# A change to a kernel

A Trainium2 kernel in raw Bass. Each change is traced through the code before it is run; then its result is given, and at the end why.

## The inputs

From the reference program:

~~~python
D_MODEL = 2048
BATCH = 1
SEQ = 256
DEPTH = 2
HEAD_DIM = 128
BLOCK = 128
WINDOW = 128
RMS_EPS = 1e-6
NEG_INF = -1e30
SWA_HEADS = 8
SWA_KV_HEADS = 2
SWA_WIDTH = SWA_HEADS * HEAD_DIM
SWA_KV_WIDTH = SWA_KV_HEADS * HEAD_DIM
MLA_HEADS = 4
MLA_NOPE_DIM = 128
MLA_ROPE_DIM = 64
MLA_V_DIM = 128
MLA_Q_RANK = 384
MLA_KV_RANK = 256
MLA_WIDTH = MLA_HEADS * MLA_V_DIM
ROPE_THETA = 10000.0
DIFF_HEADS = 4
DIFF_QK_DIM = 64
DIFF_V_DIM = 128
DIFF_QK_WIDTH = DIFF_HEADS * 2 * DIFF_QK_DIM
DIFF_WIDTH = DIFF_HEADS * DIFF_V_DIM
D_MIX = SWA_WIDTH + MLA_WIDTH + DIFF_WIDTH
SPLIT_SIZES = (SWA_WIDTH, SWA_KV_WIDTH, SWA_KV_WIDTH, SWA_WIDTH,
               MLA_Q_RANK, MLA_KV_RANK, MLA_ROPE_DIM, MLA_WIDTH,
               DIFF_QK_WIDTH, DIFF_QK_WIDTH, DIFF_WIDTH, DIFF_WIDTH)
SPLIT_OFFSETS = tuple(int(o) for o in np.cumsum(SPLIT_SIZES)[:-1])
D_IN = int(sum(SPLIT_SIZES))
DEPTH_2 = 1
H_A = 8
DH_A = 64
DILATED_PATTERNS = ((128, 1), (512, 4), (2048, 16))
H_C = 8
def setup_inputs(seed=0):
    out = dict(first_inputs(seed))
    for name, value in second_inputs(seed + 1).items():
        if name != "x":
            out[name + "_2"] = value
    return out
def setup_inputs(seed=0):
    import zlib
    import numpy as np
    out = dict(_drawn_inputs(seed))
    spreads = {}
    factors = {'norm_g': 3.264,
     'swa_sink': 59.488,
     'mla_q_norm': 8.0,
     'mla_kv_norm': 8.0,
     'diff_lambda': 3.19,
     'diff_subln': 5.437,
     'norm1_g_2': 7.158,
     'norm2_g_2': 5.288,
     'ada_b_2': 2.746,
     'dn_norm_g_2': 8.0,
     'attn_sinks_2': 49.472,
     'router_group_b_2': 38.617,
     'router_expert_b_2': 36.041,
     'final_norm_g_2': 20.987}
    for name, (base, spread) in spreads.items():
        noise = np.random.default_rng([zlib.crc32(name.encode()), seed]).standard_normal(out[name].shape)
        drawn = base * np.exp(spread * noise) if base else spread * noise
        out[name] = __import__('jax').numpy.asarray(drawn.astype(out[name].dtype))
    for name, factor in factors.items():
        out[name] = (out[name] * factor).astype(out[name].dtype)
    return out
~~~

## The kernel

This version passes the check below. Parts that the changes do not touch are left out, as marked.

~~~python
import math
from contextlib import ExitStack
import numpy as np
import concourse.bass as bass
from concourse import mybir
from concourse.alu_op_type import AluOpType as ALU
P = 128
S = 256
TT = S // P
D = 2048
KB = D // P
LAYERS = 2
U = 512
HALF = 8 * U
RING = 4
AQ, AK, AV, AG, CQ, CKV, KR, BG, DQ, DK, DV, DG, D_IN = 0, 1024, 1280, 1536, 2560, 2944, 3200, 3264, 3776, 4288, 4800, 5312, 5824
REST = D_IN - 11 * U
QR_K, KVR_K = 3, 2
UQ, UKV = 768, 1024
# ... lines 20 to 25 left out
SC128, SC64, SC192 = 128 ** -0.5, 64 ** -0.5, 192 ** -0.5
# ... lines 27 to 31 left out
C_ID, C_FREQ, C_SEL, C1 = 0, 128, 160, 161
class Parts:
    pass
class Tally:
    def __init__(self, base=0, first=0):
        self.base, self.n = base, first
    def next(self, by=1):
        self.n += by
# ... lines 40 to 52 stand in the diff
GAPS = [("gates", 0, 0)] + [(kind, t, n) for t in range(TT) for kind, n in
        [("expand", 0), ("gram", 0), ("first", 0)] + [(x, i) for i in range(1, 6) for x in ("x", "grow")] +
        [("apply", 0), ("qdec", 0)] + [(x, c) for c in (0, 1) for x in ("new", "state")]]
PAIRS2 = [("A", g) for g in range(4)] + [("C", g) for g in range(4)]
# ... lines 57 to 59 left out
def second_buffers(m):
# ... lines 61 to 67 left out
    qk = m.QK[:, :, :].rearrange("p k n -> p (k n)")
# ... lines 69 to 75 left out
    m.dt = [h4(m.PB[:, b, :, :].rearrange("p t n -> p (t n)")) for b in (0, 1)]
    m.sq2 = m.ring[:, 2, 0:2048].rearrange("p (t n) -> p t n", t=TT)
    m.g1 = m.ring[:, 2, 0:2048]
# ... lines 79 to 84 stand in the diff
def second_sync(m, sp):
    a, ring = m.a, m.ring
    load = 0
    w, wo = a["w_in_2"][0], a["w_out_2"][0]
    def half(src, width, j):
        nonlocal load
        sp.wait_ge(m.hu_used, LAYERS * PER["hu"] + RING + load - 1)
        sp.dma_start(ring[:, load % 2, 0:8 * width].rearrange("p (k n) -> p k n", k=8),
                     m.half_rows(src, j)).then_inc(m.w_in[load % 2], 16)
        load += 1
    for p, u in enumerate(ORDER2):
        hi = min((u + 1) * U, N_IN)
# ... lines 97 to 115 left out
    for dst, src in ((lev, a["cst2"][:, 0:4 * P]), (rq, a["cst2"][:, 4 * P:8 * P]), (m.ones, a["cst2"][:, 8 * P:9 * P]),
                     (m.dist[:, :, :].rearrange("p t n -> p (t n)"), a["rel_a"]),
                     (m.distm[:, :, :].rearrange("p t n -> p (t n)"), a["rel_c"]), (m.ada_part[:, :], a["cnt_a"]),
                     (m.cw_rows, a["dn_conv_w_2"][0].rearrange("j (b c) -> (j b) c", c=P)),
                     (m.sm2[:, 0:8], a["dn_a_log_2"].partition_broadcast(P)), (m.sm2[:, 8:16], a["dn_dt_bias_2"].partition_broadcast(P)),
                     (m.sm2[:, 16:24], a["attn_sinks_2"].partition_broadcast(P)), (m.sm2[:, 24:152], a["dn_norm_g_2"].partition_broadcast(P))):
        pool.dma_start(dst, src).then_inc(m.cst2_in, 16)
    n = LAYERS * PER["rin"]
    for _ in (0, 1):
# ... lines 125 to 129 left out
    for _ in range(1 + TT):
# ... lines 131 to 133 left out
def second_tensor(nc, m, pe):
    PROJ, HT, QK, Y, bank, ident = m.PROJ, m.HT, m.QK, m.Y, m.bank, m.ident
    mm = nc.tensor.matmul
    ta, td = Tally(LAYERS * PER["ta"], 1), Tally(LAYERS * PER["td"], 1)
    load = [Tally(LAYERS * 15 * 16) for _ in (0, 1)]
    pjc = LAYERS * PER["pja"]
    hu = 0
    def transposes(by_act, sources):
        t, ready, copied, ps = (ta, m.ta_ready, m.ta_copied, bank[6]) if by_act else (td, m.td_ready, m.td_copied, bank[7])
        pe.wait_ge(copied, t.now())
        for i, src in enumerate(sources):
            last = nc.tensor.transpose(ps[:, i * P:(i + 1) * P], src, ident)
        last.then_inc(ready, 1)
        t.next()
    def copied():
        pe.wait_ge(m.ta_copied, ta.now())
        pe.wait_ge(m.td_copied, td.now())
    def halves(v, width, gaps=()):
        nonlocal hu
        gaps = list(gaps)
        for j in (0, 1):
            pe.wait_ge(m.w_in[hu % 2], load[hu % 2].next(16))
            w = m.ring[:, hu % 2, 0:8 * width].rearrange("p (k n) -> p k n", k=8)
            for k in range(8):
                if k % 2 == 0 and gaps:
                    delta(*gaps.pop(0))
                for t in range(TT):
                    last = mm(bank[2 * (v % 2) + t][:, 0:width], HT[:, 8 * j + k, t * P:(t + 1) * P],
                              w[:, k, :], start=j == 0 and k == 0, stop=j == 1 and k == 7)
            last.then_inc(m.hu_used, 1)
            hu += 1
    stage = [0, 0]
    rec = 0
    def delta(kind, t, n):
# ... lines 168 to 174 left out
        if kind in ("new", "state"):
# ... lines 176 to 196 left out
        for b in (0, 1):
            A, B = bank[4 + 2 * b], bank[5 + 2 * b]
# ... lines 199 to 248 left out
    at = 0
    for p, u in enumerate(ORDER2):
        width = min(U, N_IN - u * U)
# ... lines 252 to 271 left out
    pe.wait_ge(m.pj_copied, pjc + len(ORDER2))
    cols = [A2Q, A2Q + 2 * P, A2K, A2K + 2 * P, C2Q, C2Q + 2 * P]
# ... lines 274 to 276 left out
    transposes(True, [m.ck4[:, t, i * P:(i + 1) * P] for i in (0, 1) for t in range(TT)])
    copied()
# ... lines 279 to 309 stand in the diff
        transposes(j % 2 == 0, [Y[:, t, (2 * j + b) * P:(2 * j + b + 1) * P] for b in (0, 1) for t in range(TT)])
    copied()
    for n in range(4):
        v = len(ORDER2) + n
        if n >= 2:
            pe.wait_ge(m.xo, 4 * LAYERS + n)
        else:
            pe.wait_ge(m.pj_copied, pjc + v - 1)
        halves(v, U)
def second_scalar(nc, m, act, ACT):
    A_ = nc.scalar.activation
    PROJ, bank, X, Y = m.PROJ, m.bank, m.X, m.Y
    ta = Tally(LAYERS * PER["ta"])
    def copy(dst, src):
        act.wait_ge(m.ta_ready, ta.next())
        A_(dst, src, ACT.Copy).then_inc(m.ta_copied, 1)
    act.wait_ge(m.xo, 4 * LAYERS + 1)
    for t in range(TT):
        last = A_(Y[:, t, :], X[:, t, :], ACT.Square, accum_out=m.ss[:, t:t + 1])
# ... lines 329 to 331 left out
        last = A_(Y[:, t, :], X[:, t, :], ACT.Square, accum_out=m.ss[:, t:t + 1])
# ... lines 333 to 337 left out
    at = 0
    b_ready = [0, 0]
    rec = 0
# ... lines 341 to 359 left out
    for p, u in enumerate(ORDER2):
        width = min(U, N_IN - u * U)
# ... lines 362 to 375 left out
        if p == 4:
            act.wait_ge(m.pj_copied, LAYERS * PER["pja"] + 5)
            A_(m.beta[:, :, :], PROJ[:, :, BB:BB + 8], ACT.Sigmoid).then_inc(m.beta_ready, 1)
            act.wait_ge(m.z_ready, 1)
            A_(m.ea[:, :], m.sm2[:, 0:8], ACT.Exp)
            A_(m.ez[:, :, :], m.nz[:, :, :], ACT.Exp).then_inc(m.ez_ready, 1)
            act.wait_ge(m.ez_ready, 1)
            A_(m.ez[:, :, :], m.ez[:, :, :], ACT.Ln, bias=1.0).then_inc(m.ez_ready, 1)
    for g in GAPS[at:]:
        delta(*g)
    HT = m.HT
# ... lines 387 to 405 stand in the diff
    V = nc.vector
    PROJ, bank, X, Y, HT = m.PROJ, m.bank, m.X, m.Y, m.HT
    steps = steps0
    td = Tally(LAYERS * PER["tdr"])
    def link(ins):
        nonlocal steps
        steps += 1
        ins.then_inc(m.dve_step, 1)
        dve.wait_ge(m.dve_step, steps)
    def copy(dst, src):
        dve.wait_ge(m.td_ready, td.next())
        V.tensor_copy(dst, src).then_inc(m.td_copied, 1)
# ... lines 418 to 424 left out
        last = V.scalar_tensor_tensor(X[:, t, :], X[:, t, :], m.rms[:, t:t + 1], m.fn, ALU.mult, ALU.mult)
# ... lines 426 to 430 left out
        last = V.scalar_tensor_tensor(Y[:, t, :], X[:, t, :], m.rms[:, t:t + 1], m.sc, ALU.mult, ALU.mult)
    link(last)
    for t in range(TT):
        last = V.tensor_tensor(Y[:, t, :], Y[:, t, :], m.sh, ALU.add)
# ... lines 435 to 440 left out
    rec = 0
# ... lines 442 to 447 left out
    def delta(kind, t, n):
# ... lines 449 to 459 left out
        if kind in ("new", "state"):
# ... lines 461 to 481 left out
        for b in (0, 1):
            A, B = bank[4 + 2 * b], bank[5 + 2 * b]
# ... lines 484 to 535 left out
    at = 0
# ... lines 537 to 589 left out
    for dst in (HT[:, 2:4, :], HT[:, 6:8, :], HT[:, 10:12, :]):
        copy(dst, bank[7][:, :])
    s_n, o_n = LAYERS * PER["s"], LAYERS * PER["o"]
    e_n = LAYERS * PER["e"]
    def normed(t):
        nonlocal rr
        o = Y[:, t, U:U + 1024].rearrange("p (h n) -> p h n", n=P)
        z = PROJ[:, t, BZ:BZ + 1024].rearrange("p (h n) -> p h n", n=P)
        sq_ = m.sqo.rearrange("p (h n) -> p h n", n=P)
        link(V.tensor_tensor(sq_, o, o, ALU.mult))
        link(V.tensor_reduce(m.rin16[:, 0:8], sq_, AX.X, ALU.add))
        V.tensor_scalar(m.rin16[:, 0:8], m.rin16[:, 0:8], 1.0 / P, EPS, ALU.mult, ALU.add).then_inc(m.rin_ready, 1)
        link(V.tensor_tensor(z, z, m.sm2[:, 24:152].unsqueeze(1).to_broadcast([P, 8, P]), ALU.mult))
        dve.wait_ge(m.rms_ready, LAYERS * PER["rout"] + 4 + t)
# ... lines 604 to 645 stand in the diff
    dve.wait_ge(m.rows_in, 16 * 5)
    for n in range(4):
        v = len(ORDER2) + n
        dve.wait_ge(m.hu_used, LAYERS * PER["hu"] + RING + 2 * (v + 1))
# ... lines 650 to 655 left out
        last.then_inc(m.xo, 1)
# ... lines 657 to 692 left out
    qk = m.QK[:, :, :].rearrange("p k n -> p (k n)")
    m.gn2, m.sc2, m.sh2 = qk[:, 0:D], qk[:, D:2 * D], flat[:, 2 * HALF:2 * HALF + D]
    at = 2 * HALF + D
# ... lines 696 to 704 left out
    pb = m.PB[:, :, :, :].rearrange("p a t n -> p (a t n)")
# ... lines 706 to 713 left out
    m.ps, m.gt = tile(cbf[:, 0:68], XR), tile(cbf[:, 72:140], XR)
# ... lines 715 to 722 left out
    for dst, src in ((m.gn2, a["norm2_g_2"]), (m.sc2, m.mod[:, 4 * D:5 * D]), (m.sh2, m.mod[:, 3 * D:4 * D]),
                     (m.rb[:, 0:4], a["router_group_b_2"]), (m.rb[:, 4:36], a["router_expert_b_2"])):
# ... lines 725 to 761 left out
    mm = nc.tensor.matmul
    bank, H = m.bank, m.Y
    ta, td = Tally(LAYERS * PER["ta"] + TA2, 1), Tally(LAYERS * PER["td"] + TD2, 1)
    pe.wait_ge(m.h2_ready, 1)
    for j in range(8):
        t, ready, cop, ps = (ta, m.ta_ready, m.ta_copied, bank[6]) if j % 2 == 0 else (td, m.td_ready, m.td_copied, bank[7])
# ... lines 768 to 801 left out
        ps = bank[2 + (tx.n - 1) % 2]
# ... lines 803 to 870 left out
    A_ = nc.scalar.activation
    X, Y, bank = m.X, m.Y, m.bank
    act.wait_ge(m.xo, 4 * LAYERS + 1 + 4)
    for t in range(TT):
        last = A_(Y[:, t, :], X[:, t, :], ACT.Square, accum_out=m.ss[:, t:t + 1])
# ... lines 876 to 914 left out
        last = A_(Y[:, t, :], X[:, t, :], ACT.Square, accum_out=m.ss[:, t:t + 1])
    last.then_inc(m.sq_ready, 1)
def moe_vector(nc, m, dve, AX, steps0):
    V = nc.vector
    X, Y, bank = m.X, m.Y, m.bank
    steps = steps0
    def link(ins):
        nonlocal steps
        steps += 1
        ins.then_inc(m.dve_step, 1)
        dve.wait_ge(m.dve_step, steps)
# ... lines 926 to 932 left out
        last = V.scalar_tensor_tensor(Y[:, t, :], X[:, t, :], m.rms[:, t:t + 1], m.sc2, ALU.mult, ALU.mult)
    link(last)
    for t in range(TT):
        last = V.tensor_tensor(Y[:, t, :], Y[:, t, :], m.sh2, ALU.add)
# ... lines 937 to 943 left out
    both = lambda at, n: m.cst3[:, at:at + n].unsqueeze(1).to_broadcast([P, TT, n])
# ... lines 945 to 987 left out
        last = V.tensor_scalar(m.cmax[:, i:i + 1], m.cmax[:, 0:1], float(SLOTS * i), None, ALU.is_gt)
# ... lines 989 to 1023 left out
        last = V.tensor_tensor(m.acc[:, t, :], m.acc[:, t, :], m.g2, ALU.mult)
    link(last)
    for t in range(TT):
        last = V.tensor_tensor(X[:, t, :], X[:, t, :], m.acc[:, t, :], ALU.add)
# ... lines 1028 to 1042 left out
def program(nc, ctx, a, out):
    f32, i32 = mybir.dt.float32, mybir.dt.int32
    ACT = mybir.ActivationFunctionType
    AX = mybir.AxisListType
    def sb(name, shape, dt=f32):
# ... lines 1048 to 1059 stand in the diff
    small_all = sb("small_all", [P, LAYERS * SMALL])
    cur = sb("small_cur", [P, SMALL])
# ... lines 1062 to 1067 left out
    ada_part = sb("ada_part", [P, U])
    ada_row = sb("ada_row", [1, U])
    ada_b = sb("ada_b_row", [1, U])
    ropeq = sb("rope_q", [P, TT, 4, 64])
    ropet = sb("rope_tmp", [P, TT, 4, 32])
    kr2 = sb("rope_k", [P, TT, 2, 64])
# ... lines 1074 to 1076 left out
    rin = sb("rms_in", [P, 8])
    rms = sb("rms_out", [P, 8])
    half = sb("minus_half", [P, 8])
    mx = sb("row_max", [P, 2, TT])
    mm = sb("row_max_scaled", [P, 2, TT])
    nm = sb("row_max_neg", [P, 2, TT])
    den = sb("row_sum", [P, 2, TT])
    es = sb("sink_exp", [P, 2, TT])
    rec = sb("row_rec", [P, 2, TT])
    lam = sb("lam", [P, 4])
# ... lines 1087 to 1094 stand in the diff
    h_ready, pj_ready, pj_copied, xo = (sem(n) for n in ("h_ready", "sums_ready", "proj_copied", "x_added"))
    ta_ready, ta_copied, td_ready, td_copied = (sem(n) for n in ("ta_ready", "ta_copied", "td_ready", "td_copied"))
    s_ready, s_used, m_ready, e_ready, c_ready = (
        sem(n) for n in ("scores_ready", "scores_used", "max_ready", "exp_ready", "diff_ready"))
    o_ready, o_used, sq_ready, rin_ready, rms_ready, row_ready = (
        sem(n) for n in ("o_ready", "y_ready", "squares_ready", "rms_in_ready", "rms_ready", "ada_row_ready"))
    cn_ready, rope_ready, lam_in, lam_ready, cur_ready = (
        sem(n) for n in ("c_normed", "rope_ready", "lam_in", "lam_exp", "small_cur_ready"))
    dve_step, act_step = sem("dve_step"), sem("act_step")
    m = Parts()
    m.a, m.ring, m.X, m.HT, m.PROJ, m.Y, m.QK, m.PB, m.PT, m.dist = (
        a, ring, X, HT, PROJ, Y, QK, PB, PT, dist)
    m.distm, m.cb, m.ada_part, m.ropeq, m.ropet, m.kr2, m.ss, m.rin, m.rms, m.half = (
        distm, cb, ada_part, ropeq, ropet, kr2, ss, rin, rms, half)
    m.mx, m.mm, m.nm, m.den, m.es, m.rec, m.bank, m.ident, m.w_in, m.hu_used = (
        mx, mm, nm, den, es, rec, bank, ident, w_in, hu_used)
    m.xo, m.mod_out, m.h_ready, m.pj_copied, m.ta_ready, m.ta_copied, m.td_ready, m.td_copied, m.s_ready, m.s_used = (
        xo, mod_out, h_ready, pj_copied, ta_ready, ta_copied, td_ready, td_copied, s_ready, s_used)
    m.m_ready, m.e_ready, m.c_ready, m.o_ready, m.o_used, m.sq_ready, m.rin_ready, m.rms_ready, m.dve_step, m.half_ready = (
        m_ready, e_ready, c_ready, o_ready, o_used, sq_ready, rin_ready, rms_ready, dve_step, half_ready)
    m.beta, m.g, m.z, m.nz, m.ez, m.gsum, m.egc, m.beg = (
        sb(n, [P, TT, 8]) for n in ("beta", "g_log", "z", "minus_abs_z", "exp_z", "g_sum", "g_sum_exp", "beta_g"))
    m.gl, m.egl = (sb(n, [P, TT, 8, 2]) for n in ("g_last", "g_last_exp"))
    m.ea, m.kd, m.sm2, m.cwt = sb("exp_a", [P, 8]), sb("key_decay", [P, 8]), sb("small2", [P, 152]), sb("conv_w_t", [P, 64])
# ... lines 1119 to 1124 left out
        sem(n) for n in ("rows2_in", "rows3_in", "h2_ready", "router_ready", "selected", "moe_start", "rounds_ready", "one_hot_gated",
                         "one_hot", "gather_ready", "gather_copied", "scatter_added", "scatter_ready", "down_copied", "down_ready",
                         "hidden_ready", "silu_ready", "gates_moved", "moe_done", "group_diff", "router_exp", "expert_diff",
                         "places_ready", "x_final", "out_ready", "stored"))
# ... lines 1129 to 1144 left out
    def slot(i):
        return ring[:, i % RING, :]
# ... lines 1147 to 1150 left out
    def heads(group):
        kind, g = group[0], int(group[1])
        return [(kind, g, c) for c in (0, 1)] if kind == "D" else [(kind, 2 * g + c, None) for c in (0, 1)]
# ... lines 1154 to 1232 left out
    def _(pe):
# ... lines 1234 to 1236 left out
        with pe.Fori(0, LAYERS) as l:
# ... lines 1238 to 1242 left out
            def transposes(by_act, sources):
                t, ready, copied, ps = (ta, ta_ready, ta_copied, psTA) if by_act else (td, td_ready, td_copied, psTD)
                pe.wait_ge(copied, t.now())
                for i, src in enumerate(sources):
                    last = nc.tensor.transpose(ps[:, i * P:(i + 1) * P], src, ident)
                last.then_inc(ready, 1)
                t.next()
            def copied():
                pe.wait_ge(ta_copied, ta.now())
                pe.wait_ge(td_copied, td.now())
            def proj(v, lhs, width, chunk, blocks, signal, by=1):
                for k in range(blocks):
                    for t in range(TT):
# ... lines 1256 to 1267 stand in the diff
                    last.then_inc(hu_used, 1)
                    hu += 1
            def scores(kind, h, comp):
                pe.wait_ge(s_used, s.now())
                s.next()
                copied()
                for t in range(TT):
                    out = psS[:, t * S:(t + 1) * S]
                    tok = slice(t * P, (t + 1) * P)
                    if kind == "M":
                        q = slice(64 * (h % 2), 64 * (h % 2) + 64)
                        nc.tensor.matmul(out, QK[:, 5 + h, tok], QK[:, 9 + h, :], start=True, stop=False)
                        last = nc.tensor.matmul(out, QK[q, 13 + h // 2, tok], QK[q, 15, :], start=False, stop=True)
                    elif kind == "D":
                        q = slice(64 * comp, 64 * comp + 64)
                        last = nc.tensor.matmul(out, QK[q, h, tok], QK[q, 4 + h, :], start=True, stop=True)
                    else:
# ... lines 1285 to 1375 stand in the diff
                    w = slot(hu).rearrange("p (k n) -> p k n", k=8)
                    for k in range(8):
                        g = k % 4
                        last = nc.tensor.matmul(psTD[32 * g:32 * g + 32, :], cb[:, 8 * j + k, :], w[:, k, :],
                                                start=j == 0 and k < 4, stop=j == 1 and k >= 4)
# ... lines 1381 to 1394 stand in the diff
            copied()
# ... lines 1396 to 1402 stand in the diff
        second_tensor(nc, m, pe)
        moe_tensor(nc, m, pe)
    @block.scalar
    def _(act):
        A_ = nc.scalar.activation
        steps = 0
        act.sem_inc(ta_copied, 1)
# ... lines 1410 to 1415 left out
        with act.Fori(0, LAYERS) as l:
# ... lines 1417 to 1421 left out
            def copy(dst, src):
                act.wait_ge(ta_ready, ta.next())
                A_(dst, src, ACT.Copy).then_inc(ta_copied, 1)
# ... lines 1425 to 1504 left out
            for p, u in enumerate(ORDER):
# ... lines 1506 to 1520 left out
                act.dma_start(mod[0:1, bass.ds(l * 12 * U + p * U, U)], ada_row[:, :]).then_inc(mod_out, 16)
# ... lines 1522 to 1531 stand in the diff
    @block.vector
    def _(dve):
        V = nc.vector
        steps = 0
        base = 0
        def link(ins):
            nonlocal steps
            steps += 1
            ins.then_inc(dve_step, 1)
            dve.wait_ge(dve_step, base + steps)
# ... lines 1542 to 1574 left out
        with dve.Fori(0, LAYERS) as l:
# ... lines 1576 to 1582 left out
            def copy(dst, src):
                dve.wait_ge(td_ready, l * PER["tdr"] + tdr.next())
                V.tensor_copy(dst, src).then_inc(td_copied, 1)
# ... lines 1586 to 1618 left out
            def step(kind, arg):
# ... lines 1620 to 1688 left out
                elif kind == "out":
                    dve.wait_ge(pj_copied, pjc.base + v)
                    for i, (k, h, _) in enumerate(heads(arg)):
# ... lines 1692 to 1696 left out
                        gate, to = (BG, 1024) if k == "M" else (AG, 0)
                        for t in range(TT):
                            at = t * P
                            last = V.scalar_tensor_tensor(Y[:, t, to + h * P:to + (h + 1) * P], psO[:, at:at + P], rec[:, i, t:t + 1],
                                                          PROJ[:, t, gate + h * P:gate + (h + 1) * P], ALU.mult, ALU.mult)
                        last.then_inc(o_used, 1)
            td_c.next(4)
# ... lines 1704 to 1714 stand in the diff
                td_c.next()
                dve.wait_ge(td_ready, l * PER["tdr"] + tdr.next())
                dve.wait_ge(row_b, l * 12 * 16 + (p + 1) * 16)
                if p > 0:
                    dve.wait_ge(mod_out, l * 12 * 16 + p * 16)
# ... lines 1720 to 1729 stand in the diff
                    x = X[:, t, n * U:(n + 1) * U]
# ... lines 1731 to 1736 stand in the diff
def host_constants():
# ... lines 1738 to 1758 left out
~~~

## The check

Each version is built for the chip and then run in the instruction-level simulator with its race detector on. The run must end, and the outputs must be finite and agree with the reference within bounds. A version can fail by a data race, a semaphore race, a deadlock, NaN or inf, wrong values, a read of memory that it has not written, or a refusal by the build. The simulator fills memory that was never written with NaN and refuses most reads of bytes that still belong to an earlier tile.

## Change 1, to the kernel above

~~~diff
--- before.py
+++ after.py
@@ -40,13 +40,14 @@
         return self.base + self.n
     def now(self):
         return self.base + self.n
-PER = dict(hu=56, pj=4, ta=32, td=42, tdr=30, pja=16, xo=4, s=20, m=20, e=20, c=4, o=16, q=6, rin=6, rout=6, dve=73)
+PER = dict(hu=56, pj=4, ta=32, td=42, tdr=30, pja=16, xo=4, s=20, m=20, e=20, c=4, o=16, q=6, rin=6, rout=6, dve=77)
 TASKS = {1: [("mla_norm", 0)], 2: [("mla_up", 0)], 3: [("mla_rope", 0)], 4: [("soft", "M0")],
          5: [("out", "M0"), ("soft", "M1")], 6: [("out", "M1"), ("prep_d", 0), ("soft", "D0")],
-         7: [("out", "D0"), ("soft", "D1")], 8: [("out", "D1"), ("soft", "D2")],
-         9: [("out", "D2"), ("soft", "D3"), ("prep_w", 0)], 10: [("out", "D3"), ("soft", "W0")],
-         11: [("out", "W0"), ("prep_w", 1), ("soft", "W1")],
-         12: [("out", "W1"), ("soft", "W2"), ("out", "W2"), ("soft", "W3"), ("out", "W3")]}
+         7: [("out", "D0"), ("soft", "D1"), ("out", "D1"), ("soft", "D2")],
+         8: [("out", "D2"), ("soft", "D3"), ("out", "D3"), ("prep_w", 0), ("soft", "W0")],
+         9: [("out", "W0"), ("soft", "W1")], 10: [("out", "W1"), ("prep_w", 1), ("soft", "W2")],
+         11: [("out", "W2"), ("soft", "W3")], 12: [("out", "W3")]}
+DIRECT = (1, 2, 11)
 K_LEV, K_U, K_NEG, K_ONE = 0, 6 * P, 7 * P, 8 * P
 ORDER2 = (3, 4, 5, 6, 9, 0, 1, 2, 10, 7, 8)
 PIECES = 8
@@ -79,6 +80,10 @@
     m.fn, m.gn = m.PROJ[:, 0, 0:D], m.PROJ[:, 0, D:2 * D]
     m.sc, m.sh = m.PROJ[:, 1, 0:D], m.PROJ[:, 1, D:2 * D]
     m.cw_rows = m.kr2[:, :, :, :].rearrange("p t h n -> p (t h n)")[0:64, 0:P]
+    m.pbs = [m.PB[:, :, :, :], qk[:, 0:1024].rearrange("p (a t n) -> p a t n", a=2, t=TT)]
+    m.pts = [m.PT[:, :, :, :], qk[:, 1024:1536].rearrange("p (a b c) -> p a b c", a=TT, b=TT)]
+    m.stats = [(m.mx, m.mm, m.nm, m.den, m.es, m.rec),
+               [qk[:, 1536 + 4 * i:1540 + 4 * i].rearrange("p (a t) -> p a t", a=2) for i in range(6)]]
     m.ck4 = m.PT[:, :, :, :].rearrange("p a b c -> p a (b c)")
     m.tmp = m.ring[:, 3, 0:2 * U].rearrange("p (t n) -> p t n", t=TT)
     m.sqo = m.ring[:, 3, 2 * U:4 * U]
@@ -279,31 +284,45 @@
     s_n, o_n, e_n = LAYERS * PER["s"], LAYERS * PER["o"], LAYERS * PER["e"]
     def scores(kind, h):
         nonlocal s_n
-        pe.wait_ge(m.s_used, s_n + 1)
+        pe.wait_ge(m.s_used, s_n)
         q = slice(64 * (h % 2), 64 * (h % 2) + 64)
         qb, kb = (h // 2, 4 + h // 2) if kind == "A" else (8 + h // 2, 12 + h // 4)
         for t in range(TT):
-            last = mm(bank[4][:, t * S:(t + 1) * S], HT[q, qb, t * P:(t + 1) * P], HT[q, kb, :], start=True, stop=True)
+            last = mm(bank[(4, 3)[h % 2]][:, t * S:(t + 1) * S], HT[q, qb, t * P:(t + 1) * P], HT[q, kb, :], start=True, stop=True)
         last.then_inc(m.s_ready, 1)
         s_n += 1
-    def out(kind, h, i):
-        nonlocal o_n, e_n
+    def flip(kind, h, n):
+        nonlocal e_n
         e_n += 1
+        i = h % 2
         pe.wait_ge(m.c_ready if kind == "A" else m.e_ready, (LAYERS * PER["c"] + h + 1) if kind == "A" else e_n)
-        transposes(True, [m.PB[:, i, qt, kt * P:(kt + 1) * P] for kt in range(TT) for qt in range(TT)])
-        pe.wait_ge(m.o_used, o_n + 1)
-        pe.wait_ge(m.ta_copied, ta.now())
+        pe.wait_ge(m.ta_copied, ta.now() - 1)
+        for k, (kt, qt) in enumerate([(kt, qt) for kt in range(TT) for qt in range(TT)]):
+            last = nc.tensor.transpose(bank[(6, 1)[i]][:, k * P:(k + 1) * P], m.pbs[n % 2][:, i, qt, kt * P:(kt + 1) * P], ident)
+        last.then_inc(m.ta_ready, 1)
+        ta.next()
+    def out(kind, h):
+        nonlocal o_n
+        i = h % 2
+        pe.wait_ge(m.o_used, o_n)
+        pe.wait_ge(m.ta_copied, ta.now() - 1 + i)
         v = A2V + h * 64 if kind == "A" else C2V + (h // 4) * 64
         for t in range(TT):
             for kt in range(TT):
-                last = mm(bank[5][:, t * P:t * P + 64], m.PT[:, kt, t, :], PROJ[:, kt, v:v + 64], start=kt == 0, stop=kt == TT - 1)
+                last = mm(bank[(5, 2)[i]][:, t * P:t * P + 64], m.pts[i][:, kt, t, :], PROJ[:, kt, v:v + 64], start=kt == 0, stop=kt == TT - 1)
         last.then_inc(m.o_ready, 1)
         o_n += 1
-    for n, (kind, g) in enumerate(PAIRS2):
-        for i in (0, 1):
-            scores(kind, 2 * g + i)
-        for i in (0, 1):
-            out(kind, 2 * g + i, i)
+    for n in range(len(PAIRS2) + 1):
+        if n < len(PAIRS2):
+            for i in (0, 1):
+                scores(PAIRS2[n][0], 2 * PAIRS2[n][1] + i)
+        if n:
+            kind, g = PAIRS2[n - 1]
+            for i in (0, 1):
+                flip(kind, 2 * g + i, n - 1)
+            for i in (0, 1):
+                out(kind, 2 * g + i)
+    pe.wait_ge(m.ta_copied, ta.now())
     pe.wait_ge(m.o_used, o_n + 1)
     pe.wait_ge(m.on_done, TT)
     for j in range(8):
@@ -387,19 +406,24 @@
     for dst in (HT[:, 0:2, :], HT[:, 4:6, :], HT[:, 8:10, :], HT[:, 12:14, :]):
         copy(dst, bank[6][:, :])
     m_n, e_n = LAYERS * PER["m"], 0
-    for kind, g in PAIRS2:
-        for i in (0, 1):
-            h = 2 * g + i
-            m_n += 1
-            act.wait_ge(m.m_ready, m_n)
-            if kind == "C":
-                A_(m.es[:, i, :], m.mm[:, i, :], ACT.Exp, bias=m.sm2[:, 16 + h:17 + h], scale=-1.0)
-            for t in range(TT):
-                kw = {} if kind == "A" else {"accum_out": m.den[:, i, t:t + 1]}
-                last = A_(m.PB[:, i, t, :], m.PB[:, i, t, :], ACT.Exp, bias=m.nm[:, i, t:t + 1], scale=SC64, **kw)
-            last.then_inc(m.e_ready, 1)
-        for i in (0, 1):
-            copy(m.PT[:, :, :, :], bank[6][:, :])
+    for n in range(len(PAIRS2) + 1):
+        if n < len(PAIRS2):
+            kind, g = PAIRS2[n]
+            _, mm_, nm, den, es, _ = m.stats[n % 2]
+            for i in (0, 1):
+                h = 2 * g + i
+                m_n += 1
+                act.wait_ge(m.m_ready, m_n)
+                if kind == "C":
+                    A_(es[:, i, :], mm_[:, i, :], ACT.Exp, bias=m.sm2[:, 16 + h:17 + h], scale=-1.0)
+                for t in range(TT):
+                    kw = {} if kind == "A" else {"accum_out": den[:, i, t:t + 1]}
+                    x = m.pbs[n % 2][:, i, t, :]
+                    last = A_(x, x, ACT.Exp, bias=nm[:, i, t:t + 1], scale=SC64, **kw)
+                last.then_inc(m.e_ready, 1)
+        if n:
+            for i in (0, 1):
+                copy(m.pts[i], bank[(6, 1)[i]][:, :])
     for j in range(0, 8, 2):
         copy(HT[:, 2 * j:2 * j + 2, :], bank[6][:, :])
 def second_vector(nc, m, dve, AX, steps0):
@@ -604,42 +628,53 @@
         link(V.tensor_tensor(o, o, m.rms16[:, 0:8].unsqueeze(2).to_broadcast([P, 8, P]), ALU.mult))
         V.tensor_tensor(o, o, z, ALU.mult).then_inc(m.on_done, 1)
     dve.wait_ge(m.oc_done, 2 * TT)
-    for n, (kind, g) in enumerate(PAIRS2):
+    def soft(n):
+        nonlocal s_n
+        kind, g = PAIRS2[n]
+        mx, mm_, nm, _, _, _ = m.stats[n % 2]
         for i in (0, 1):
             h = 2 * g + i
             s_n += 1
             dve.wait_ge(m.s_ready, s_n)
-            pb, ps = m.PB[:, i, :, :], bank[4][:, :].rearrange("p (t n) -> p t n", t=TT)
+            pb, ps = m.pbs[n % 2][:, i, :, :], bank[(4, 3)[i]][:, :].rearrange("p (t n) -> p t n", t=TT)
             V.scalar_tensor_tensor(pb, m.rel[kind], -SLOPES8[h] / SC64, ps, ALU.mult, ALU.add).then_inc(m.s_used, 1)
             dve.wait_ge(m.s_used, s_n + 1)
-            link(V.tensor_reduce(m.mx[:, i, :], pb, AX.X, ALU.max))
+            link(V.tensor_reduce(mx[:, i, :], pb, AX.X, ALU.max))
             if kind == "C":
-                link(V.tensor_scalar(m.mm[:, i, :], m.mx[:, i, :], SC64, m.sm2[:, 16 + h:17 + h], ALU.mult, ALU.max))
-                last = V.tensor_scalar(m.nm[:, i, :], m.mm[:, i, :], -1.0, None, ALU.mult)
+                link(V.tensor_scalar(mm_[:, i, :], mx[:, i, :], SC64, m.sm2[:, 16 + h:17 + h], ALU.mult, ALU.max))
+                last = V.tensor_scalar(nm[:, i, :], mm_[:, i, :], -1.0, None, ALU.mult)
             else:
-                last = V.tensor_scalar(m.nm[:, i, :], m.mx[:, i, :], -SC64, None, ALU.mult)
+                last = V.tensor_scalar(nm[:, i, :], mx[:, i, :], -SC64, None, ALU.mult)
             last.then_inc(m.m_ready, 1)
-        if n < TT:
-            normed(n)
+    for n in range(len(PAIRS2) + 1):
+        if n < len(PAIRS2):
+            soft(n)
+        if n in (1, 3):
+            normed(n // 2)
+        if n == 0:
+            continue
+        kind, g = PAIRS2[n - 1]
+        _, _, _, den, es, rec_ = m.stats[(n - 1) % 2]
         for i in (0, 1):
             h = 2 * g + i
             e_n += 1
             dve.wait_ge(m.e_ready, e_n)
             if kind == "A":
-                pb = m.PB[:, i, :, :]
+                pb = m.pbs[(n - 1) % 2][:, i, :, :]
                 for t in range(TT):
                     last = V.scalar_tensor_tensor(pb[:, t, :], pb[:, t, :], 1.0, m.cnt[:, t, :], ALU.mult, ALU.mult,
-                                                  accum_out=m.den[:, i, t:t + 1])
+                                                  accum_out=den[:, i, t:t + 1])
                 last.then_inc(m.c_ready, 1)
                 dve.wait_ge(m.c_ready, LAYERS * PER["c"] + h + 1)
             else:
-                link(V.tensor_tensor(m.den[:, i, :], m.den[:, i, :], m.es[:, i, :], ALU.add))
-            link(V.reciprocal(m.rec[:, i, :], m.den[:, i, :]))
+                link(V.tensor_tensor(den[:, i, :], den[:, i, :], es[:, i, :], ALU.add))
+            link(V.reciprocal(rec_[:, i, :], den[:, i, :]))
+        for i in (0, 1):
             o_n += 1
             dve.wait_ge(m.o_ready, o_n)
-            to = (0 if kind == "A" else 1536) + h * 64
+            to = (0 if kind == "A" else 1536) + (2 * g + i) * 64
             for t in range(TT):
-                last = V.tensor_scalar(Y[:, t, to:to + 64], bank[5][:, t * P:t * P + 64], m.rec[:, i, t:t + 1], None, ALU.mult)
+                last = V.tensor_scalar(Y[:, t, to:to + 64], bank[(5, 2)[i]][:, t * P:t * P + 64], rec_[:, i, t:t + 1], None, ALU.mult)
             last.then_inc(m.o_used, 1)
     for j in range(1, 8, 2):
         copy(HT[:, 2 * j:2 * j + 2, :], bank[7][:, :])
@@ -1048,12 +1083,16 @@
         return ctx.enter_context(nc.sbuf_tensor(name, shape, dt))
     def sem(name):
         return ctx.enter_context(nc.semaphore(name))
-    ring = sb("weight_ring", [P, RING, HALF])
+    def both(name, shape):
+        with nc.sbuf_tensor(name, shape, f32) as whole:
+            pass
+        return whole, sb(name + "_parts", shape, mybir.dt.float32r)
+    ring, ring_r = both("weight_ring", [P, RING, HALF])
     X = sb("x_res", [P, TT, D])
-    HT = sb("h_t", [P, KB, S])
-    PROJ = sb("proj", [P, TT, D_IN])
+    HT, HT_r = both("h_t", [P, KB, S])
+    PROJ, PROJ_r = both("proj", [P, TT, D_IN])
     Y = sb("y", [P, TT, D])
-    QK = sb("qk_t", [P, 16, S])
+    QK, QK_r = both("qk_t", [P, 16, S])
     PB = sb("p_buf", [P, 2, TT, S])
     PT = sb("p_t", [P, TT, TT, P])
     cst = sb("cst", [P, C1])
@@ -1087,8 +1126,12 @@
     bank = [ctx.enter_context(nc.psum_tensor(f"bank{i}", [P, U], f32)) for i in range(8)]
     psS, psO, psTA, psTD = bank[4], bank[5], bank[6], bank[7]
     ident = cst[:, C_ID:C_ID + P]
+    y_hi, y_lo = HT_r, QK_r
+    w_at = (D_IN - 4 * U, 0)
+    w_hi, w_hi_f = ([x[:, :, at:at + 4 * U].rearrange("p t (k n) -> p t k n", k=4) for at in w_at] for x in (PROJ_r, PROJ))
     w_in = [sem(f"weights_in{i}") for i in range(RING)]
     loading = sem("first_columns_loading")
+    w_hi_ready, w_lo_ready, y_hi_ready = (sem(n) for n in ("weights_rounded", "weights_remainder", "y_rounded"))
     hu_used = sem("half_unit_used")
     in_x, in_small, in_pos, half_ready, cb_ready, angles_ready, setup_a, row_b, mod_out = (
         sem(n) for n in ("x_in", "small_in", "pos_in", "half_ready", "c_bcast_ready", "angles_ready", "setup_a", "ada_b_in", "mod_out"))
@@ -1256,12 +1299,18 @@
                         last = nc.tensor.matmul(bank[2 * (v % 2) + t][:, 0:width], lhs[:, k, t * P:(t + 1) * P],
                                                 chunk(k), start=k == 0, stop=k == blocks - 1)
                 last.then_inc(signal, by)
-            def halves(v):
+            def halves(v, steps):
                 nonlocal hu
+                total, at, queue = sum(x for x, _ in steps) + 1, 0, []
+                for x, do in steps:
+                    at += x
+                    queue.append((16 * at // total, do))
                 for j in (0, 1):
                     pe.wait_ge(w_in[hu % RING], load[hu % RING].next(16))
                     w = slot(hu).rearrange("p (k n) -> p k n", k=8)
                     for k in range(8):
+                        while queue and queue[0][0] <= 8 * j + k:
+                            queue.pop(0)[1]()
                         for t in range(TT):
                             last = nc.tensor.matmul(bank[2 * (v % 2) + t][:, :], HT[:, 8 * j + k, t * P:(t + 1) * P],
                                                     w[:, k, :], start=j == 0 and k == 0, stop=j == 1 and k == 7)
@@ -1285,91 +1334,124 @@
                         last = nc.tensor.matmul(out, QK[:, 8 + h if h < 4 else h - 4, tok], QK[:, 12 + h // 4, :],
                                                 start=True, stop=True)
                 last.then_inc(s_ready, 1)
-            def weighted(pb, value):
+            def flip(pb):
                 transposes(True, [PB[:, pb, qt, kt * P:(kt + 1) * P] for kt in range(TT) for qt in range(TT)])
+            def weighted(value):
                 pe.wait_ge(o_used, o.now())
-                ob = psO
                 o.next()
                 pe.wait_ge(ta_copied, ta.now())
                 for t in range(TT):
                     for kt in range(TT):
-                        last = nc.tensor.matmul(ob[:, t * P:(t + 1) * P], PT[:, kt, t, :], value(kt),
+                        last = nc.tensor.matmul(psO[:, t * P:(t + 1) * P], PT[:, kt, t, :], value(kt),
                                                 start=kt == 0, stop=kt == TT - 1)
                 last.then_inc(o_ready, 1)
-            def step(kind, arg):
+            def mla_up():
+                copied()
+                for n, (lo, hi) in enumerate(((0, 512), (512, 768))):
+                    if n == 0:
+                        pe.wait_ge(pj_copied, pjc.base + 2)
+                    else:
+                        pe.wait_ge(pj_copied, pjc.base + 3)
+                    proj(3 + n, QK[:, 0:3, :], hi - lo, lambda k: uq[:, k, lo:hi], QR_K, pj_ready)
+                for n in range(2):
+                    pe.wait_ge(pj_copied, pjc.base + 4 + n)
+                    proj(5 + n, QK[:, 3:5, :], U, lambda k: ukv[k][:, n * U:(n + 1) * U], KVR_K,
+                         hu_used if n else pj_ready, 2 if n else 1)
+            def flip_ready(arg, i):
+                if arg[0] == "D":
+                    pe.wait_ge(c_ready, c.next())
+                elif i == 0:
+                    pe.wait_ge(e_ready, e_of[arg] - 1)
+                else:
+                    pe.wait_ge(e_ready, e_of[arg])
+                flip(i)
+            def begin(arg, *h):
+                if arg not in e_of:
+                    e_of[arg] = e.next(2)
+                scores(*h)
+            def rope_queries():
+                pe.wait_ge(rope_ready, l + 1)
+                transposes(True, [ropeq[:, t, 2 * i:2 * i + 2, :] for i in (0, 1) for t in range(TT)])
+            def evacuated(v, do):
+                pe.wait_ge(pj_copied, pjc.base + v)
+                do()
+            def pieces(kind, arg, v):
                 if kind == "mla_norm":
                     pe.wait_ge(cn_ready, l + 1)
                     cq = lambda b, t: PROJ[:, t, CQ + b * P:CQ + (b + 1) * P]
-                    for b in ((0, 1), (2, 3), (4,)):
-                        transposes(False, [cq(i, t) for i in b for t in range(TT)])
-                elif kind == "mla_up":
-                    copied()
-                    for n, (lo, hi) in enumerate(((0, 512), (512, 768))):
-                        if n == 0:
-                            pe.wait_ge(pj_copied, pjc.base + 2)
-                        else:
-                            pe.wait_ge(pj_copied, pjc.base + 3)
-                        proj(3 + n, QK[:, 0:3, :], hi - lo, lambda k: uq[:, k, lo:hi], QR_K, pj_ready)
-                    for n in range(2):
-                        pe.wait_ge(pj_copied, pjc.base + 4 + n)
-                        proj(5 + n, QK[:, 3:5, :], U, lambda k: ukv[k][:, n * U:(n + 1) * U], KVR_K,
-                             hu_used if n else pj_ready, 2 if n else 1)
-                elif kind == "mla_rope":
-                    pe.wait_ge(pj_copied, pjc.base + 8)
-                    for h in (0, 2):
-                        transposes(h == 0, [mlaq[:, t, (h + i) * 192:(h + i) * 192 + P] for i in (0, 1) for t in range(TT)])
-                    for h in (0, 2):
-                        transposes(h == 0, [mlakv[:, t, (h + i) * S:(h + i) * S + P] for i in (0, 1) for t in range(TT)])
-                    pe.wait_ge(rope_ready, l + 1)
-                    transposes(True, [ropeq[:, t, 2 * i:2 * i + 2, :] for i in (0, 1) for t in range(TT)])
-                    transposes(False, [kr2[:, t, :, :] for t in range(TT)])
-                elif kind == "prep_d":
-                    for i, at in enumerate((DQ, DQ + 2 * P, DK, DK + 2 * P)):
-                        transposes(i % 2 == 0, [PROJ[:, t, at + b * P:at + (b + 1) * P] for b in (0, 1) for t in range(TT)])
-                elif kind == "prep_w":
-                    for i, at in enumerate(((AQ, AQ + 2 * P, AK), (AQ + 4 * P, AQ + 6 * P))[arg]):
-                        transposes(i % 2 == 0, [PROJ[:, t, at + b * P:at + (b + 1) * P] for b in (0, 1) for t in range(TT)])
-                elif kind == "soft":
-                    for h in heads(arg):
-                        scores(*h)
-                elif kind == "out":
-                    if arg[0] == "D":
-                        h = int(arg[1])
-                        pe.wait_ge(c_ready, c.next())
-                        weighted(0, lambda kt: PROJ[:, kt, DV + h * P:DV + (h + 1) * P])
-                    else:
-                        for i, (k, h, _) in enumerate(heads(arg)):
-                            if i == 0:
-                                pe.wait_ge(e_ready, e_of[arg] - 1)
-                            else:
-                                pe.wait_ge(e_ready, e_of[arg])
-                            at = AG + h * S + P if k == "M" else AV + (h // 4) * P
-                            weighted(i, lambda kt: PROJ[:, kt, at:at + P])
+                    return [(1, lambda b=b: transposes(False, [cq(i, t) for i in b for t in range(TT)])) for b in ((0, 1), (2, 3), (4,))]
+                if kind == "mla_up":
+                    return [(1, mla_up)]
+                if kind == "mla_rope":
+                    out = []
+                    for x, width in ((mlaq, 192), (mlakv, S)):
+                        for h in (0, 2):
+                            out.append((1, lambda h=h, x=x, width=width: evacuated(8, lambda: transposes(
+                                h == 0, [x[:, t, (h + i) * width:(h + i) * width + P] for i in (0, 1) for t in range(TT)]))))
+                    return out + [(1, rope_queries), (1, lambda: transposes(False, [kr2[:, t, :, :] for t in range(TT)]))]
+                if kind in ("prep_d", "prep_w"):
+                    cols = (DQ, DQ + 2 * P, DK, DK + 2 * P) if kind == "prep_d" else ((AQ, AQ + 2 * P, AK), (AQ + 4 * P, AQ + 6 * P))[arg]
+                    return [(1, lambda i=i, at=at: evacuated(v, lambda: transposes(
+                        i % 2 == 0, [PROJ[:, t, at + b * P:at + (b + 1) * P] for b in (0, 1) for t in range(TT)])))
+                            for i, at in enumerate(cols)]
+                if kind == "soft":
+                    return [(1, lambda h=h: begin(arg, *h)) for h in heads(arg)]
+                out = []
+                for i, (k, h, _) in enumerate(heads(arg)):
+                    if k == "D" and i == 1:
+                        break
+                    at = {"M": AG + h * S + P, "D": DV + h * P, "W": AV + (h // 4) * P}[k]
+                    out.append((1 if i else 4, lambda i=i: flip_ready(arg, i)))
+                    out.append((1, lambda at=at: weighted(lambda kt: PROJ[:, kt, at:at + P])))
+                return out
+            def ada_sum():
+                pe.wait_ge(td_copied, td.now())
+                nc.tensor.matmul(psTD[0:1, :], cst[:, C_SEL:C_SEL + 1], ada_part[:, :], start=True, stop=True)\
+                    .then_inc(td_ready, 1)
+                td.next()
+            def split_halves(v, n):
+                nonlocal hu
+                for j in (0, 1):
+                    i = 2 * n + j
+                    pe.wait_ge(w_hi_ready, l * 8 + i + 1)
+                    lo = ring_r[:, hu % RING, :].rearrange("p (k n) -> p k n", k=8)
+                    for k in range(8):
+                        hi = w_hi[i % 2][:, k // 4, k % 4, :]
+                        for part in (y_hi, y_lo):
+                            for t in range(TT):
+                                nc.tensor.matmul(bank[2 * (v % 2) + t][:, :], part[:, 8 * j + k, t * P:(t + 1) * P], hi,
+                                                 start=j == 0 and k == 0 and part is y_hi, stop=False)
+                    pe.wait_ge(w_lo_ready, l * 8 + i + 1)
+                    for k in range(8):
+                        for t in range(TT):
+                            last = nc.tensor.matmul(bank[2 * (v % 2) + t][:, :], y_hi[:, 8 * j + k, t * P:(t + 1) * P],
+                                                    lo[:, k, :], start=False, stop=j == 1 and k == 7)
+                    last.then_inc(hu_used, 1)
+                    hu += 1
             pe.wait_ge(h_ready, l + 1)
             for j in range(8):
                 transposes(j % 2 == 0, [Y[:, t, (2 * j + b) * P:(2 * j + b + 1) * P] for b in (0, 1) for t in range(TT)])
             copied()
             e_of = {}
             v = 0
+            later = []
             for p, u in enumerate(ORDER):
                 if v >= 2:
                     pe.wait_ge(pj_copied, pjc.base + v - 1)
                 if u == 11:
+                    for _, do in later:
+                        do()
                     pe.wait_ge(w_in[0], load[0].next(32))
                     pe.wait_ge(w_in[1], load[1].next(32))
                     proj(v, HT, REST, lambda k: rest[:, k, :], KB, pj_ready)
                 else:
-                    halves(v)
+                    halves(v, later)
                 v += 1
-                for kind, arg in TASKS.get(p, ()):
-                    if kind == "soft":
-                        e_of[arg] = e.next(2)
-                    if kind in ("prep_d", "prep_w"):
-                        pe.wait_ge(pj_copied, pjc.base + v)
-                    step(kind, arg)
-                    if kind == "mla_up":
-                        v += 4
-                        hu += 2
+                later = []
+                if u == 11:
+                    mla_up()
+                    v += 4
+                    hu += 2
                 pe.wait_ge(td_copied, td.now())
                 for j in (0, 1):
                     pe.wait_ge(w_in[hu % RING], load[hu % RING].next(16))
@@ -1381,14 +1463,20 @@
                     last.then_inc(hu_used, 1)
                     hu += 1
                 td.next()
-                pe.wait_ge(td_copied, td.now())
-                nc.tensor.matmul(psTD[0:1, :], cst[:, C_SEL:C_SEL + 1], ada_part[:, :], start=True, stop=True)\
-                    .then_inc(td_ready, 1)
-                td.next()
+                later = [(1, ada_sum)]
+                if p in DIRECT:
+                    ada_sum()
+                    later = []
+                for kind, arg in TASKS.get(p, ()):
+                    if kind != "mla_up":
+                        later += pieces(kind, arg, v)
+                if p in DIRECT:
+                    for _, do in later:
+                        do()
+                    later = []
             for kind, arg in TASKS[12]:
-                if kind == "soft":
-                    e_of[arg] = e.next(2)
-                step(kind, arg)
+                for _, do in pieces(kind, arg, v):
+                    do()
             pe.wait_ge(o_used, o.now())
             for j in range(8):
                 transposes(j % 2 == 0, [Y[:, t, (2 * j + b) * P:(2 * j + b + 1) * P] for b in (0, 1) for t in range(TT)])
@@ -1396,7 +1484,7 @@
             for n in range(4):
                 if n >= 2:
                     pe.wait_ge(xo, xoc.base + n)
-                halves(v)
+                split_halves(v, n)
                 v += 1
             assert hu == PER["hu"] and ta.n - 1 == PER["ta"] and td.n - 1 == PER["td"], (hu, ta.n, td.n)
             assert s.n - 1 == PER["s"] and e.n == PER["e"] and o.n - 1 == PER["o"] and c.n == PER["c"], (s.n, e.n, o.n, c.n)
@@ -1522,10 +1610,23 @@
                 if p < 11:
                     load_b(p + 1)
             act.wait_ge(mod_out, l * 12 * 16 + 12 * 16)
+            def round_weights(n):
+                i = n % RING
+                loads = 15 if i < 2 else 14
+                act.wait_ge(w_in[i], (l * loads + loads - 1 + n // RING) * 16)
+                A_(w_hi[n % 2], slot(n).rearrange("p (t k n) -> p t k n", t=2, k=4), ACT.Copy).then_inc(w_hi_ready, 1)
+            act.wait_ge(o_used, l * PER["o"] + 1 + 8)
+            round_weights(0)
             for kind, arg in TASKS[12]:
                 step(kind, arg)
             for j in range(0, 8, 2):
-                copy(HT[:, 2 * j:2 * j + 2, :], psTA[:, :])
+                act.wait_ge(ta_ready, ta.next())
+                A_(y_hi[:, 2 * j:2 * j + 2, :], psTA[:, :], ACT.Copy).then_inc(y_hi_ready, 1)
+            act.wait_ge(o_used, l * PER["o"] + 1 + PER["o"])
+            for n in range(1, 8):
+                if n >= 2:
+                    act.wait_ge(hu_used, l * PER["hu"] + RING + 48 + n - 1)
+                round_weights(n)
             assert ta.n == PER["ta"] and pj.n == PER["pj"] and pjc.n == PER["pja"] and mr.n == PER["m"], (ta.n, pj.n, pjc.n, mr.n)
         second_scalar(nc, m, act, ACT)
         moe_scalar(nc, m, act, ACT)
@@ -1704,11 +1805,8 @@
             v = 0
             for p, u in enumerate(ORDER):
                 v += 1
-                for kind, arg in TASKS.get(p, ()):
-                    step(kind, arg)
-                    td_c.next({"mla_norm": 3, "mla_rope": 3, "prep_d": 2, "prep_w": 1}.get(kind, 0))
-                    if kind == "mla_up":
-                        v += 4
+                if u == 11:
+                    v += 4
                 hu_at += 4
                 dve.wait_ge(hu_used, l * PER["hu"] + RING + hu_at)
                 V.tensor_copy(ada_part[:, :], psTD[:, :]).then_inc(td_copied, 1)
@@ -1720,10 +1818,29 @@
                 V.tensor_tensor(ada_row[:, :], psTD[0:1, :], ada_b[:, :], ALU.add).then_inc(td_copied, 1)
                 dve.wait_ge(td_copied, td_c.next())
                 dve.sem_inc(row_ready, 1)
+                for kind, arg in TASKS.get(p, ()):
+                    step(kind, arg)
+                    td_c.next({"mla_norm": 3, "mla_rope": 3, "prep_d": 2, "prep_w": 1}.get(kind, 0))
+            def remainders(n):
+                dve.wait_ge(w_hi_ready, l * 8 + n + 1)
+                w = slot(n).rearrange("p (t k n) -> p t k n", t=2, k=4)
+                lo = ring_r[:, n % RING, :].rearrange("p (t k n) -> p t k n", t=2, k=4)
+                V.tensor_tensor(lo, w, w_hi_f[n % 2], ALU.subtract).then_inc(w_lo_ready, 1)
+            remainders(0)
             for kind, arg in TASKS[12]:
                 step(kind, arg)
-            for j in range(1, 8, 2):
-                copy(HT[:, 2 * j:2 * j + 2, :], psTD[:, :])
+            for j in range(8):
+                dst = slice(2 * j, 2 * j + 2)
+                if j % 2 == 0:
+                    dve.wait_ge(y_hi_ready, l * 4 + j // 2 + 1)
+                else:
+                    dve.wait_ge(td_ready, l * PER["tdr"] + tdr.next())
+                    link(V.tensor_copy(y_hi[:, dst, :], psTD[:, :]))
+                ps, cop = (psTD, td_copied) if j % 2 else (psTA, ta_copied)
+                V.tensor_tensor(y_lo[:, dst, :], ps[:, :].rearrange("p (a n) -> p a n", a=2), HT[:, dst, :], ALU.subtract)\
+                    .then_inc(cop, 1)
+            for n in range(1, 4):
+                remainders(n)
             for n in range(4):
                 dve.wait_ge(hu_used, l * PER["hu"] + RING + 50 + 2 * n)
                 for t in range(TT):
@@ -1731,6 +1848,9 @@
                     last = V.tensor_tensor(x, x, bank[2 * (v % 2) + t][:, :], ALU.add)
                 last.then_inc(xo, 1)
                 v += 1
+                if n in (0, 1):
+                    remainders(4 + 2 * n)
+                    remainders(5 + 2 * n)
             assert tdr.n == PER["tdr"] and steps == PER["dve"] and q.n == PER["q"] and rr.n == PER["rout"], (tdr.n, steps, q.n, rr.n)
         steps2 = second_vector(nc, m, dve, AX, LAYERS * PER["dve"] + setup_steps)
         moe_vector(nc, m, dve, AX, steps2)
~~~

### Trace

1. The diff, hunk by hunk.
- Constants: `PER["dve"]` 73→77, TASKS moved earlier, `DIRECT = (1, 2, 11)`.
- `second_buffers`: second copies of probabilities, transposed probabilities and statistics in QK columns 0–1559.
- `second_tensor`, `second_scalar`, `second_vector`: PAIRS2 pipelined by one pair; banks 4/3 (scores), 6/1 (flips), 5/2 (outputs).
- `program`: `both` gives ring, HT, PROJ and QK a float32r twin; `w_hi`, `y_hi`, `y_lo`; three semaphores.
- Layer loop on TensorE: attention pieces placed inside `halves`; `split_halves` for the output projection.
- ScalarE and VectorE: `round_weights`, `remainders`, split Y copies; on VectorE the tasks now follow the ada row.

2. Twin names. `both` leaves the first tensor's context and then allocates the same shape under `_parts`. The design needs both at one address; same size and immediate reuse of the freed place give that. Each float32r matmul operand here must have a float32r writer: `w_hi` by ScalarE `A_(w_hi[n % 2], ...)`, `lo` by VectorE into `ring_r`, `y_hi` by ScalarE (even j) and VectorE (odd j), `y_lo` by VectorE. All four are written under that name before the matmuls. How the builder treats the handle after its context has ended is not shown; no refusal follows from the printed lines.

3. Arithmetic of the split. Products formed: y_hi·w_hi, y_lo·w_hi, y_hi·lo. Only the lo·lo term is missing, which is second order. `start` holds only for j=0, k=0, `part is y_hi`; `stop` only at j=1, k=7. One `start` per bank, banks `2*(v%2)+t`, each a full 512 columns. Values hold.

4. Is `w_hi[0]` written over live data? It lies in PROJ columns 3776–5823 (DQ to DG). ScalarE waits `o_used` ≥ 16l+9, that is eight outputs: M gives 4, D gives 4. ScalarE has also passed the soft W3 task of p=11, whose `m_ready` VectorE gives after D3. `w_hi[1]`, columns 0–2047, overlaps AV and AG, and waits `o_used` ≥ 16l+17, all sixteen. Closed.

5. Weight semaphores. Slots 0 and 1 get 15 loads per layer, others 14. n=0: (15l+14)·16; n=4: (15l+15)·16; n=2: (14l+13)·16. TensorE's `hu` is 48 there (22 + 2 + 24), so half i sits in slot i%4, matching `slot(n)`. VectorE's in-place remainder follows `w_hi_ready`, thus ScalarE's read; the reload follows `hu_used`.

6. Does the chain lock? `round_weights(2)` needs `hu_used` 56l+53, half 0 done; half 0 needs remainder 0, done before TASKS[12], and Y. Round 3 needs half 1, which needs remainder 1. VectorE then does 2 and 3. Round 4 needs half 2, fed by remainder 2; VectorE has added n=0 before remainder 4. Half 4 needs `xo` of n=0, given. Remainder 5 needs half 3 done, fed by remainder 3. Half 5 uses remainder 5. Then n=1 is added, round 6 needs half 4, round 7 half 5. Half 7 ends it. No cycle. Reuse of `w_hi[n%2]` waits on exactly half n−2, which itself waited for VectorE's remainder n−2.

7. Y copies. Even j: ScalarE reads bank 6, increments `y_hi_ready`; VectorE then reads bank 6 and increments `ta_copied`. The two reads never overlap, so the collision named on the Trainium skill's PSUM page does not arise. `ta_copied` now has increments from two engines, but each transpose waits for the previous count, so only one is outstanding. Odd j: four `link`s per layer, 73+4=77. `copied()` precedes `split_halves`.

8. Layer pieces. VectorE now does ada p, then tasks p. TensorE puts `ada_sum` first in `later`, then the pieces, inside halves of p+1: same order. td count: 4+3+3+2+2+24+4=42, as PER says. VectorE waits `hu_at` +4 per p; for p=2 this is mla_up's 2 plus ada's 2. mla_up waits on `pj_copied`, and ScalarE's assert gives it all 16. Pieces use banks 4–7, the open groups banks 0–3.

9. PT has one buffer in the layer. Pieces run flip 0, weighted 0, flip 1; ScalarE's next copy waits for flip 1's `ta_ready`. TensorE matmuls complete in program order (Trainium skill, TensorE page), so weighted 0 has read PT. Closed.

10. Do the earlier tasks read projected columns? prep_w 0 at p=8 needs units 0 and 2; out W0 at p=9 needs unit 3; prep_w 1 at p=10 needs unit 1; out W2 at p=11 needs unit 4. `ORDER` is among the lines left out, so this is open. The waits `evacuated(v, ...)` and `pj_copied` do cover every unit up to that p.

11. Second phase, scores. `s_used` stands at 41 on entry, consistent with the old wait `s_n + 1`. Heads 1 and 2 need 40 and 41, head 3 needs 42: head 1 read, same bank 4. Bank 3 is free by `pj_copied` ≥ pjc+11.

12. Flips: wait `ta.now() - 1`, all but the latest, and banks 6/1 alternate. `out` 0 waits for flip 0's copy, `out` 1 for both. `pts[i]` is rewritten only after the next pair's flip, which TensorE issues after both outs. `o_used` ≥ o_n leaves one head outstanding across banks 5/2.

13. Pair loop. Iteration n: TensorE scores n, flip n−1, out n−1; ScalarE exp n, copies n−1; VectorE soft n, multiply n−1, evacuate n−1. Soft n overwrites `pbs[n%2]` after `o_ready` of pair n−2. First trip has scores and soft only; last (n=8) only the drain. `den` and `es` are read after `e_ready`, and the statistics are rewritten after both outputs of n−2. `normed(0)`, `normed(1)` run at n=1 and 3, before `on_done` is awaited.

14. QK columns 0–1559: other views of qk are in left-out lines. VectorE's first write there is at n=1, after `oc_done`. MoE's `gn2` fills QK later; its load stands in one loop with `sh2`. After the pair loop banks 0–3 are reused only after `ta_copied` and `o_used` are full.

15. Weighing. No printed line gives a lock, race or bad value. The riskiest new access is the rounded weight in PROJ and the in-place remainder in the ring; `act.wait_ge(o_used, ...)`, `w_lo_ready` and the `hu_used` waits close them. What stays open is the unit order (step 10) and the paired names (step 2). The forecast is a pass.

Verdict before the run: it passes the check (chance of passing: 70 in 100).

### Result

The version read memory that it had not written, or went out of bounds.

~~~text
RuntimeError: Attempt to read data for sbuf tensor proj (id: 11) accessed memory that's potentially conflicting with
  - proj_parts (line 1083, 
~~~

## Trying a fix

The message names a read through `proj` of bytes held by `proj_parts`, the float32r twin allocated at line 1083; the rest is cut. In each layer `round_weights(0)` has ScalarE write `w_hi[0]`, PROJ columns 3776 to 5823, through `PROJ_r`. VectorE passes `w_hi_ready` and `remainders(0)` reads the same bytes as `w_hi_f[0]`, built on `PROJ`. That is likely the first read that crosses names: the ring operand there was loaded under its own name, and `ring_r` is only written. Step 2 checked the writers' names for the matmuls, not the names of these VectorE reads. The change's `w_hi_f` set it off. A repair has to read rounded values under the name that wrote them. The same slip stands in the Y split: `y_hi` is written through `HT_r`, yet the subtraction reads `HT[:, dst, :]`. Both reads are moved to the twin; values and semaphores stay.

~~~diff
--- before.py
+++ after.py
@@ -1129,5 +1129,5 @@
     y_hi, y_lo = HT_r, QK_r
     w_at = (D_IN - 4 * U, 0)
-    w_hi, w_hi_f = ([x[:, :, at:at + 4 * U].rearrange("p t (k n) -> p t k n", k=4) for at in w_at] for x in (PROJ_r, PROJ))
+    w_hi = [PROJ_r[:, :, at:at + 4 * U].rearrange("p t (k n) -> p t k n", k=4) for at in w_at]
     w_in = [sem(f"weights_in{i}") for i in range(RING)]
     loading = sem("first_columns_loading")
@@ -1826,5 +1826,5 @@
                 w = slot(n).rearrange("p (t k n) -> p t k n", t=2, k=4)
                 lo = ring_r[:, n % RING, :].rearrange("p (t k n) -> p t k n", t=2, k=4)
-                V.tensor_tensor(lo, w, w_hi_f[n % 2], ALU.subtract).then_inc(w_lo_ready, 1)
+                V.tensor_tensor(lo, w, w_hi[n % 2], ALU.subtract).then_inc(w_lo_ready, 1)
             remainders(0)
             for kind, arg in TASKS[12]:
@@ -1838,5 +1838,5 @@
                     link(V.tensor_copy(y_hi[:, dst, :], psTD[:, :]))
                 ps, cop = (psTD, td_copied) if j % 2 else (psTA, ta_copied)
-                V.tensor_tensor(y_lo[:, dst, :], ps[:, :].rearrange("p (a n) -> p a n", a=2), HT[:, dst, :], ALU.subtract)\
+                V.tensor_tensor(y_lo[:, dst, :], ps[:, :].rearrange("p (a n) -> p a n", a=2), y_hi[:, dst, :], ALU.subtract)\
                     .then_inc(cop, 1)
             for n in range(1, 4):
~~~

Both subtractions now read the tensor name that last wrote their bytes, and the shapes, addresses, waits and counts are unchanged. Later reads under the plain names should follow fresh writes under those names. The new risk is a VectorE operand of float32r beside a float32 one, which the build may refuse. A fault later in the run, in the left-out unit order or the pipelined second phase, could also have been hidden. A pass is more likely than not. Chance of passing: 72 in 100.

The patched version passed the check.

The message names only `proj` as the tensor read, and the pass confirms that the read of the `w_hi` bytes through that plain name was what stopped the run, and that the build takes a float32r operand beside a float32 one. Addresses, instructions and order are as before, so the patch quiets the check's ownership rule and gives up no overlap. The hunks for `w_hi` were not run without the one for `y_hi`, so no run shows that the latter is needed. "`ring_r` is only written" holds for the subtraction; TensorE reads it later as `lo`. The patched version was not run on a chip.

## Why change 1 failed

The deciding rule is the stated check: most reads of bytes that still belong to another tile are refused, this one among them, whatever semaphore orders them behind the write. Before the change the ring, `HT`, `PROJ` and `QK` had one name each, so no such read could arise.

The repair satisfies the ownership rule rather than altering the arithmetic. Only the checker objects: `dve.wait_ge(w_hi_ready, l * 8 + n + 1)` waits on an increment attached to the writing ACTIVATE, which the Trainium skill's PSUM page says fires on completion.

The trace in hindsight. Step 2 went wrong. It checked one direction only, that each float32r matmul operand "must have a float32r writer", and ended on "no refusal follows from the printed lines", which the run refuted. Reads through the plain handles after a write through the twin were never listed. Step 5 then treated `remainders` as an ordering matter and did not look at its third operand; step 7 did the same with `HT[:, dst, :]` and looked only at bank 6 and the counts.

The printed line `for x in (PROJ_r, PROJ)` shows that `w_hi` and `w_hi_f` are views of two tensors. With the stated refusal of bytes that belong to an earlier tile, it pointed to this read before the run.

Step 15 named the paired names as open, but step 2 had raised them as a worry about the builder and a handle whose context had ended, not about this read. Its claim that the waits "close them" was too wide for the rounded weight in PROJ: the patched version passed with them unchanged, but they do not settle which name owns the bytes. The numbers of steps 4, 7 and 8 hold: columns 3776 to 5823, four links per layer and 42 for td.

To carry over. When a change puts a second tensor over the bytes of a first, list every read through either name and check that the last writer of those bytes used the same name; a semaphore that orders the two does not satisfy this checker.
